# A change to a kernel

A Trainium2 kernel in raw Bass. Each change is traced through the code before it is run; then its result is given, and at the end why.

## The inputs

From the reference program:

~~~python
D_MODEL = 2048
BATCH = 1
SEQ = 256
DEPTH = 1
DEC_BATCH = 8
DEC_SEQ = 8
PAST_LEN = 2048
PAGE_SIZE = 128
N_HEADS = 16
N_KV = 4
HPG = N_HEADS // N_KV
HEAD_DIM = 64
ROPE_DIM = HEAD_DIM // 4
ROPE_THETA = 500000.0
BLOCK = 64
N_SEL = 16
WINDOW = 512
Q_BLOCK = 16
RW_HEADS = 16
RW_HEAD = 64
RW_DIM = RW_HEADS * RW_HEAD
LORA_W = 64
LORA_A = 64
LN_X_EPS = 64e-5
D_FF = 5632
CONV_W = 3
NORM_EPS = 1e-6
ATT_DIM = N_HEADS * HEAD_DIM
KV_COLS = 2 * N_KV * HEAD_DIM
SHIFT_COLS = 3 * RW_DIM + LORA_W + LORA_A
PROJ_SIZES = (ATT_DIM, KV_COLS, KV_COLS, KV_COLS, 3 * N_HEADS, SHIFT_COLS, 2 * D_MODEL)
RWKV_SIZES = (RW_DIM, RW_DIM, RW_DIM, LORA_W, LORA_A)
PROJ_COLS = ATT_DIM + 3 * KV_COLS + 3 * N_HEADS + SHIFT_COLS + 2 * D_MODEL
NEG = -1e30
kernel_name = 'nsa_rwkv7_convffn_hybrid_step'
~~~

The reference program's inputs, by name, type and shape:

~~~text
x_prompt: float32 [1, 256, 2048]
x_sample: float32 [8, 8, 2048]
cache_kv_cmp: float32 [1, 160, 128, 2, 4, 64]
cache_kv_sel: float32 [1, 160, 128, 2, 4, 64]
page_table: int32 [8, 16]
cache_kv_win: float32 [1, 8, 512, 2, 4, 64]
state_wkv: float32 [1, 8, 16, 64, 64]
state_shift: float32 [1, 8, 3200]
state_conv: float32 [1, 8, 2, 11264]
norm1_g: float32 [1, 2048]
w_in: float32 [1, 2048, 9904]
q_gain: float32 [1, 64]
k_gains: float32 [1, 3, 64]
w_cmp: float32 [1, 2, 64, 64]
mu_shift: float32 [1, 3200]
w0: float32 [1, 1024]
w_lora_w: float32 [1, 64, 1024]
a0: float32 [1, 1024]
w_lora_a: float32 [1, 64, 1024]
k_k: float32 [1, 1024]
k_a: float32 [1, 1024]
r_k: float32 [1, 1024]
ln_x_w: float32 [1, 1024]
ln_x_b: float32 [1, 1024]
w_branch_a: float32 [1, 1024, 2048]
w_branch_b: float32 [1, 1024, 2048]
w_out: float32 [1, 2048, 2048]
norm2_g: float32 [1, 2048]
w_up: float32 [1, 2048, 11264]
conv_w: float32 [1, 3, 11264]
conv_b: float32 [1, 11264]
w_down: float32 [1, 5632, 2048]
~~~

## The kernel

This version passes the check below. Parts that the changes do not touch are left out, as marked.

~~~python
from contextlib import ExitStack
import numpy as np
import concourse.bass as bass
from concourse import mybir
F32 = mybir.dt.float32
F32R = mybir.dt.float32r
I32 = mybir.dt.int32
ALU = mybir.AluOpType
ACT = mybir.ActivationFunctionType
AX = mybir.AxisListType
ds = bass.ds
DM = 2048
# ... lines 13 to 34 left out
NT = T + NS
# ... lines 36 to 41 left out
KD = DM // P
# ... lines 43 to 48 left out
RING = KD * NT + 3 * 4096
CONST = {}
def _const_layout():
    at = 0
    for name, n in (("ident", 128), ("halves", 128), ("group", 128), ("fold", 32), ("blocksum", 62), ("rope", 48),
                    ("causal", 256), ("newmask", 8), ("winmask", 8), ("earlier", 1024), ("vis", 16),
                    ("gram", 320), ("eye", 32), ("chunk", 16), ("reset", 320), ("eps", 4), ("ones", 128)):
# ... lines 56 to 59 left out
def shape_constants():
# ... lines 61 to 97 left out
    r = np.ones(320)
# ... lines 99 to 102 left out
    put("ones", np.ones((P, 128)))
# ... lines 104 to 113 left out
        self.sem, self.names, self.cursor = sem, list(names), 0
# ... lines 115 to 118 left out
    def turn(self):
        assert self.cursor == len(self.names), self.names[self.cursor:]
        self.cursor = 0
    def start(self, eng):
        eng.sem_inc(self.sem, 1)
    def at(self, name, turn=0):
# ... lines 125 to 129 left out
        self.eng, self.sem, self.n, self.base, self.before = eng, sem, 0, 0, None
# ... lines 131 to 140 left out
        self.base, self.n, self.before = 0, self.before + self.per * turns, None
class Parts:
    SLOTS, KG, COLS = 4, 4, 256
    def __init__(self, nc, scope, sems, name, granules):
        def sb(part, dt):
            return scope.enter_context(nc.sbuf_tensor(f"{name}_{part}", [P, self.SLOTS, self.KG, self.COLS], dt))
# ... lines 147 to 178 left out
def _layer(nc, a, o, top):
    def sb(name, shape, dt=F32):
        return top.enter_context(nc.sbuf_tensor(name, shape, dt))
# ... lines 182 to 184 left out
    def sem(name):
        s = scope[0].enter_context(nc.semaphore(name))
        if scope[0] is early:
            early_sems.append(s)
        return s
# ... lines 190 to 203 left out
    placed("xT")
    xT = sb("xT", [P, KD, NT])
    oT = sb("oT", [P, 8, NT])
    nH = sb("n_hi", [P, KD, NT], F32R)
# ... lines 208 to 210 left out
    low_dram = nc.dram_tensor("n_lo_kept", (P, KD, NT), F32R, kind="Internal").ap()
    x_kept = nc.dram_tensor("x_kept", (P, KD, NT), F32, kind="Internal").ap()
    att_kept = nc.dram_tensor("att_kept", (P, 8, NT), F32, kind="Internal").ap()
    gate_kept = nc.dram_tensor("gate_kept", (2, KD, P, NT), F32, kind="Internal").ap()
    def low_part(scope, name):
        return scope.enter_context(nc.sbuf_tensor(name, [P, KD, NT], F32R))
    def ring_of(scope, name):
        return scope.enter_context(nc.sbuf_tensor(name, [P, RING], F32))[:, :]
    psum = top.enter_context(nc.psum_tensor("banks", [P, 8, 512], F32))
    bank = [psum[:, i, :] for i in range(8)]
    def const(name, *shape):
        at, n = CONST[name]
        v = cst[:, at:at + n]
        if len(shape) == 2:
            v = v.rearrange("p (a b) -> p a b", b=shape[1])
        if len(shape) == 3:
            v = v.rearrange("p (a b c) -> p a b c", b=shape[1], c=shape[2])
        return v
# ... lines 229 to 245 left out
    ident = const("ident")
# ... lines 247 to 252 left out
    def tile_pair(pe, parts, at, j, banks, nL, cols=(0, 1)):
        parts.ready(pe, at, j)
        for h in cols:
            for kk in range(4):
                k = j % 4 * 4 + kk
                last = three_passes(banks[h][:, 0:NT], parts.hi[:, j % 4, kk, h * P:(h + 1) * P], parts.lo[:, j % 4, kk, h * P:(h + 1) * P],
                                    nH[:, k, :], nL[:, k, :], True, k == 0, k == KD - 1)
        last.then_inc(parts.used, 1)
    def norm_full(dve, k, full, gain, rstd, normed, lowered):
        if k >= 2:
            dve.wait_ge(lowered, k - 1)
        nc.vector.scalar_tensor_tensor(out=full[:, k % 2, :], in0=xT[:, k, :], scalar=vec(gain, k), in1=rstd,
                                       op0=ALU.mult, op1=ALU.mult).then_inc(normed, 1)
    def norm_low(dve, k, full, nL, halved, lowered):
        dve.wait_ge(halved, k + 1)
        nc.vector.tensor_tensor(nL[:, k, :], full[:, k % 2, :], nH[:, k, :].bitcast(F32), ALU.subtract).then_inc(lowered, 1)
    def norm_parts(dve, parts, full, nL, gain, rstd, normed, halved, lowered):
        for k in range(KD + 1):
            if k < KD:
                norm_full(dve, k, full, gain, rstd, normed, lowered)
            if k:
                norm_low(dve, k - 1, full, nL, halved, lowered)
            if k and k % 4 == 0:
                parts.cut(dve, 0, k // 4 - 1)
    def norm_high(act, parts, full, normed, halved):
        for k in range(KD):
# ... lines 279 to 285 left out
    def load_low(eng, nL):
        for q in range(4):
            eng.dma_start(nL[:, 4 * q:4 * q + 4, :], low_dram[:, 4 * q:4 * q + 4, :]).then_inc(low_landed[q], 16)
    products = ExitStack()
    nL = low_part(products, "n_lo_qkv")
    oflat = oT[:, :, :].rearrange("p a b -> p (a b)")
    full1 = oflat[:, 0:2 * NT].rearrange("p (a b) -> p a b", b=NT)
    rstd1 = oflat[:, 2 * NT:3 * NT]
    parts = Parts(nc, products, parts_sems, "qkv", 44)
    scope[0] = early
    def load_and_norm():
        w = Carve(work)
# ... lines 298 to 309 stand in the diff
                sp.dma_start(cst[:, :], a["shape_constants"]).then_inc(const_in, 16)
                for t, (t0, n) in enumerate(TOK):
                    src = a["x_prompt"][0, t0:t0 + n, :] if t < 2 else a["x_sample"].rearrange("b t d -> (b t) d")
                    sp.dma_start(xin[0:n, t, :], src).then_inc(x_in, 16)
                sp.wait_ge(x_in, 48)
                for g in range(4):
                    parts.load(sp, 0, g, a["w_in"].rearrange("l (k p) c -> p (l k) c", p=P)[:, 4 * g:4 * g + 4, 0:256])
            @block.scalar
            def _(act):
# ... lines 319 to 330 left out
                for k in range(KD):
                    act.wait_ge(x_t, k + 1)
                    nc.scalar.copy(xT[:, k, :], bank[k % 4][:, 0:NT]).then_inc(x_got, 1)
                act.wait_ge(summed, 1)
                nc.scalar.activation(rms, bank[4][:, 0:NT], ACT.Sqrt, bias=const("eps")[:, 0:1], scale=1.0 / DM).then_inc(rooted, 1)
            @block.tensor
            def _(pe):
# ... lines 338 to 341 left out
                    nc.tensor.transpose(bank[6][:, 88 * j:88 * j + 88], crow[0:88, j, :], ident[0:88, 0:88])
                nc.tensor.matmul(bank[5][:, 0:256], const("ones")[0:1, :], grow[0:1, :], start=True, stop=True).then_inc(vec_t, 1)
                pe.wait_ge(x_in, 48)
                for k in range(KD):
                    if k >= 4:
                        pe.wait_ge(x_got, k - 3)
# ... lines 348 to 367 stand in the diff
    load_and_norm()
    w = Carve(work)
    pkv = w(3, ATT + 3 * KVC)
    gates = w(3, 48)
    def project_qkv():
# ... lines 373 to 378 left out
        normed, halved, lowered = sem("n1_normed"), sem("n1_halved"), sem("n1_lowered")
        taken, cleared, low_out = sem("qkv_taken"), sem("qkv_cleared"), sem("qkv_low_out")
        norm_sq, rooted, ready, stored = sem("qkv_sq"), sem("qkv_root"), sem("qkv_ready"), sem("qkv_stored")
# ... lines 382 to 386 left out
        with nc.Block() as block:
# ... lines 388 to 417 left out
            def _(pe):
                parts.start_use(pe)
                def turn(c):
                    pe.wait_ge(held, c + 1)
                    if c >= 2:
                        pe.wait_ge(taken, 2 * (c - 1))
                    settled(pe)
                    m = min(P, width(c))
                    for i in range(2 if c < 10 else 1):
                        for t, (t0, n) in enumerate(TOK):
                            out = bank[4 + c % 2][0:n, 256 * t + P * i:256 * t + P * i + m] if t < 2 else bank[6 + c % 2][0:n, P * i:P * i + m]
                            last = nc.tensor.transpose(out, byfeat[0:m, c % 2 * 2 + i, t0:t0 + n], ident[0:m, 0:m])
                    last.then_inc(turned, 1)
                for c in range(NCH):
                    for g in range(4 * c, 4 * c + 4):
                        if g < 4:
                            pe.wait_ge(lowered, 4 * g + 4)
                        if g % 4 == 0 and c >= 2:
                            pe.wait_ge(held, c - 1)
                        if c < 10:
                            tile_pair(pe, parts, 0, g, bank[2 * (c % 2):2 * (c % 2) + 2], nL)
                        else:
                            parts.ready(pe, 0, g)
                            for kk in range(4):
                                k = g % 4 * 4 + kk
                                last = three_passes(bank[0][0:48, 0:NT], parts.hi[:, g % 4, kk, 0:48], parts.lo[:, g % 4, kk, 0:48],
                                                    nH[:, k, :], nL[:, k, :], True, k == 0, k == KD - 1)
# ... lines 445 to 449 left out
            def _(act):
# ... lines 451 to 466 left out
                def root(c):
                    act.wait_ge(norm_sq, NORMED.index(c) + 1)
                    nc.scalar.activation(rt, ss, ACT.Sqrt, bias=const("eps")[:, 0:1], scale=1.0 / HD).then_inc(rooted, 1)
                norm_high(act, parts, full1, normed, halved)
                act.wait_ge(cleared, 1)
# ... lines 472 to 478 left out
                        if c - 2 in NORMED:
                            root(c - 2)
                hold(NCH - 1)
                take(NCH - 2)
                take(NCH - 1)
# ... lines 484 to 493 stand in the diff
                tt = nc.vector.tensor_tensor
                norm_parts(dve, parts, full1, nL, "norm1_g", rstd1, normed, halved, lowered)
                def norm_and_rotate(c):
                    n = NORMED.index(c)
                    dve.wait_ge(taken, 2 * c + 2)
# ... lines 499 to 501 left out
                    dve.wait_ge(rooted, n + 1)
# ... lines 503 to 506 left out
                    cos, sin = (const("rope", 3, 2, 8)[:, :, j:j + 1, :].to_broadcast([P, 3, 4, 8]) for j in range(2))
# ... lines 508 to 534 left out
    def prompt_setup():
# ... lines 536 to 543 left out
        with nc.Block() as block:
# ... lines 545 to 556 left out
            def _(pe):
# ... lines 558 to 575 left out
                for t in range(2):
                    last = nc.tensor.matmul(bank[6][0:NP_BLK, :], const("blocksum")[:, 30 - 2 * t:34 - 2 * t], prod[:, t, :], start=t == 0, stop=t == 1)
# ... lines 578 to 622 left out
    xT_rows = xT[:, :, :].rearrange("p a t -> p (a t)")
# ... lines 624 to 633 left out
        return nc.values_load_multi_w_load_instructions(numbers, engines=[mybir.EngineType.SP], min_val=0, max_val=a["cache_kv_cmp"].shape[1] - 1)[1]
    def load_summed(sp, q, four):
        for j in range(4):
            sp.dma_start(slot[f"c{q}"][:, j:j + 1, :], cmp_[ds(four[j], 1), :, :].rearrange("n t c -> t n c")).then_inc(landed[f"c{q}"], 16)
    def load_selected(sp, i, four):
        for j in range(4):
            sp.dma_start(sel_slot[i % 7][:, j:j + 1, :], sel_[ds(four[j], 1), :, :].rearrange("n t c -> t n c")).then_inc(sel_landed[i % 7], 16)
# ... lines 641 to 643 left out
    def prompt_attention():
# ... lines 645 to 651 left out
        S = v(2, 2, T)
# ... lines 653 to 663 left out
        with nc.Block() as block:
# ... lines 665 to 675 left out
            def _(pe):
# ... lines 677 to 685 left out
                with pe.Fori(0, HPG) as h:
# ... lines 687 to 737 left out
            def _(act):
                AC.start(act)
                with act.Fori(0, HPG) as h:
                    act.wait_ge(PE.sem, PE.before(h))
                    for gp in range(2):
                        AC.done(f"q{gp}", nc.scalar.copy(qs[:, gp:gp + 1, :], qT[:, gp, ds(h, 1), :]))
# ... lines 744 to 768 left out
            def _(dve):
# ... lines 770 to 772 left out
                vis = const("vis", 2, 2, 4)
                with dve.Fori(0, HPG) as h:
# ... lines 775 to 778 left out
                    gv = gates[:, 0:2, :].rearrange("p t (g h c) -> p t g h c", h=HPG, c=3)[:, :, :, ds(h, 1), :].rearrange("p t g a c -> p t g (a c)")
# ... lines 780 to 794 left out
                    def soft(u):
# ... lines 796 to 799 left out
                        m = const("causal")[:, 0:T] if qi else const("causal")[:, P:T]
# ... lines 801 to 808 left out
                    def out(u):
# ... lines 810 to 815 left out
                        dst = orow[:, qi, :].rearrange("p (g h d) -> p g h d", h=HPG, d=HD)[:, 2 * gp + e, ds(h, 1), :].rearrange("p a d -> p (a d)")
# ... lines 817 to 831 left out
    def sample_attention():
# ... lines 833 to 841 left out
        S = v2(PAST + TS)
# ... lines 843 to 848 left out
        summed, sums_got = sem("sa_summed"), sem("sa_sums_got")
# ... lines 850 to 871 left out
        with nc.Block() as block:
            @block.sync
            def _(sp):
# ... lines 875 to 885 left out
                sp.wait_ge(summed, 1)
# ... lines 887 to 889 left out
                for b in range(LAST):
# ... lines 891 to 894 left out
                    if after:
                        sp.wait_ge(summed, b + 2)
# ... lines 897 to 928 left out
            def _(pe):
                PE.start(pe)
                mm, tr = nc.tensor.matmul, nc.tensor.transpose
                def block_sums(b):
                    for n in Q:
                        pe.wait_ge(PL.sem, PL.at(f"m{n}", b))
                        for j in range(4):
                            pg = 4 * n + j
                            last = mm(bank[0][group(j), :], const("blocksum")[:, 30 - 2 * pg:62 - 2 * pg], slot[f"c{n}"][:, j, :], start=n == 0, stop=n == 3)
                    last.then_inc(summed, 1)
                def turn(b, last_one):
# ... lines 940 to 958 left out
                    for gp in range(2):
                        last = mm(bank[7][:, 32 * gp:32 * gp + 32], vsum[:, gp * P:(gp + 1) * P], const("fold"), start=True, stop=True)
# ... lines 961 to 966 left out
                    mm(bank[7][:, 96:128], const("group"), pc[:, 0, :], start=True, stop=True)
# ... lines 968 to 1044 left out
            def _(act):
                AC.start(act)
                def take_sums(b):
                    act.wait_ge(summed, b * 1 + 1)
# ... lines 1049 to 1094 left out
            def _(dve):
# ... lines 1096 to 1098 left out
                def turn(b):
# ... lines 1100 to 1122 left out
                    DV.done("snew", tt(S[:, PAST:], bank[0][:, 0:TS], const("newmask"), ALU.add))
# ... lines 1124 to 1127 left out
                    own(tt(Sw[:, 0:TS], bank[5][:, 0:TS], const("winmask"), ALU.add))
                    own(tt(Sw[:, WIN:], bank[7][:, 128:136], const("newmask"), ALU.add))
# ... lines 1130 to 1147 left out
    nL = overlay("n_lo_shift", "xT", 0, [P, KD, NT])
# ... lines 1149 to 1154 left out
    def project_shift():
# ... lines 1156 to 1168 left out
        with nc.Block() as block:
            @block.sync
            def _(sp):
                sp.dma_start(srow[0:DB, :], a["state_shift"][0]).then_inc(prev_in, 16)
                with sp.Fori(0, 3) as i:
# ... lines 1174 to 1189 left out
                def turn(i, first):
                    for c in range(4):
                        pe.wait_ge(taken, i * 8 + (2 * c + 2))
                        for g in range(4 * c, 4 * c + 4):
                            if first and c == 0:
                                pe.wait_ge(low_landed[g], 16)
                            tile_pair(pe, parts, i * 16, g, bank[2 * (c % 2):2 * (c % 2) + 2], nL)
# ... lines 1197 to 1228 left out
                def turn(i, first):
                    for c in range(4):
                        for g in range(4 * c, 4 * c + 4):
                            parts.round(act, i * 16, g)
                        if c:
                            take_chunk(i, c - 1)
                        elif not first:
                            take_chunk(i - 1, 3)
# ... lines 1237 to 1286 left out
                def turn(i, first):
                    for c in range(4):
                        for g in range(4 * c, 4 * c + 4):
                            parts.cut(dve, i * 16, g)
                        if c:
                            mix_chunk(i, c - 1)
                        elif not first:
                            mix_chunk(i - 1, 3)
# ... lines 1295 to 1336 left out
    def recurrence():
# ... lines 1338 to 1340 left out
        before, to_end = v(NT), v(NT)
# ... lines 1342 to 1355 left out
        S = v2(17, HD)
# ... lines 1357 to 1387 left out
        DV3 = Steps(sem("rw_dve_norm"), ["y", "centred", "squared", "out"])
# ... lines 1389 to 1413 left out
        with nc.Block() as block:
# ... lines 1415 to 1438 left out
                def turn(p, first, final):
                    for n in range(16):
                        gate_load(p, n)
                        if n == 3 and not first:
                            gate_store(p - 1, 3)
                            store(p - 1)
                        if n == 3 and not final:
                            load(p + 1)
                        if n >= 7 and n % 4 == 3:
                            gate_store(p, n // 4 - 1)
# ... lines 1449 to 1461 left out
            def _(pe):
# ... lines 1463 to 1490 left out
                def spread(p):
                    pe.wait_ge(DV3.sem, DV3.at("squared", p))
                    PE3.done("var", mm(bank[6][:, 0:NT], halves, yq, start=True, stop=True))
                    PE3.turn()
                def gate(p, first_piece, n_pieces):
                    for piece in range(first_piece, first_piece + n_pieces):
# ... lines 1497 to 1502 left out
                        last = three_passes(bank[7][:, 0:NT], gate_high[n % 4][:, kk, :], gate_low[n % 4][:, kk, :],
                                            nH[:, k, :], nL[:, k, :], True, k == 0, k == KD - 1)
                        if kk == 3:
                            last.then_inc(gate_used, 1)
                def turn(p, first, final):
                    for e in range(2):
# ... lines 1509 to 1541 left out
                        PE.done(f"n1_{e}", last)
# ... lines 1543 to 1549 left out
                        pe.wait_ge(AC.sem, AC.at(f"n1_{e}", p))
# ... lines 1551 to 1697 left out
            def _(act):
# ... lines 1699 to 1720 left out
                def norm_root(p):
                    act.wait_ge(PE3.sem, PE3.at("var", p))
                    AC3.done("lnroot", nc.scalar.activation(yq, bank[6][:, 0:NT], ACT.Sqrt, bias=const("eps")[:, 1:2], scale=1.0 / HD))
# ... lines 1724 to 1816 left out
                with act.Fori(1, NPAIR - 1) as p:
# ... lines 1818 to 1821 left out
            def _(pool):
# ... lines 1823 to 1828 left out
                def values(p):
                    pool.wait_ge(PE2.sem, PE2.before(p))
                    settled(pool)
                    PL2.done("v", nc.gpsimd.tensor_copy(vP[:, 0:NT], z[:, ds(p + 16, 1), :].rearrange("p a t -> p (a t)")))
# ... lines 1833 to 1837 left out
                def turn(p, final):
                    if not final:
                        values(p + 1)
                    pool.wait_ge(AC2.sem, AC2.at("tm3", p))
                    for e in range(2):
                        h = slice(64 * e, 64 * e + 64)
                        for s_ in range(2):
                            rows_, n, c = (P, 2, 2) if s_ == 0 else (64, 1, 4)
                            m = chunk[0:rows_, 2 * s_:2 * s_ + c].unsqueeze(1).unsqueeze(3).to_broadcast([rows_, n, c, HD])
                            for dst, q in ((Bm, 1), (Vm, 3)):
                                src = tm[0:rows_, q, 2 * s_:2 * s_ + n, h].unsqueeze(2).to_broadcast([rows_, n, c, HD])
                                out = dst[0:rows_, e, 256 * s_:256 * s_ + 256].rearrange("p (j c k) -> p j c k", j=n, c=c)
                                last = nc.gpsimd.tensor_tensor(out, src, m, ALU.mult)
                            PL.done(f"m{s_}_{e}", last)
                    for e in range(2):
                        pool.wait_ge(DV.sem, DV.at(f"gram{e}", p))
                        if e == 1:
                            pool.wait_ge(PE.sem, PE.at("y0", p))
                        for i in range(2):
                            k = 1 + 2 * i
                            m = chunk[:, 6:10].unsqueeze(1).unsqueeze(3).to_broadcast([P, 2, 4, 32])
                            src = GM[:, 0:2, 32 * k:32 * k + 32].unsqueeze(2).to_broadcast([P, 2, 4, 32])
                            nc.gpsimd.tensor_tensor(GMx[:, 0:2, i, :].rearrange("p j (a b) -> p j a b", b=32), src, m, ALU.mult)
                            m = chunk[0:64, 6:8].unsqueeze(2).to_broadcast([64, 2, 32])
                            src = kind(2, k, slice(0, 64)).unsqueeze(1).to_broadcast([64, 2, 32])
                            last = nc.gpsimd.tensor_tensor(GMx[0:64, 2, i, 0:64].rearrange("p (a b) -> p a b", b=32), src, m, ALU.mult)
                        PL.done(f"x{e}", last)
                        gate_lower(p, range(3, 8) if e == 0 else range(8, 16 if final else 19))
                    PL.turn()
                values(0)
                gate_lower(0, range(3))
                with pool.Fori(0, NPAIR - 1) as p:
# ... lines 1870 to 1872 left out
            def _(dve):
# ... lines 1874 to 1878 left out
                def at_pair(x, p):
                    return x[:, ds(p, 1), :].rearrange("p a t -> p (a t)")
                def zt(p, base):
                    return at_pair(z, p + base)
                def pv(name, p):
                    return vecs[:, ds(p + VEC[name][0], 1)]
                def logs(p):
                    own(nc.vector.tensor_scalar(lw, at_pair(decay_in, p), -float(np.exp(-0.5)), None, ALU.mult))
                    own(nc.vector.tensor_tensor_scan(lg, const("reset"), lw, 0.0, ALU.mult, ALU.add))
# ... lines 1888 to 1935 left out
                def turn(p, first, final):
                    for e in range(2):
# ... lines 1938 to 1944 left out
                        DV.done(f"r0_{e}", tt(R, GM[:, :, 0:32], const("eye").unsqueeze(1).to_broadcast([P, 3, 32]), ALU.add))
# ... lines 1946 to 2010 left out
                    DV3.done("squared", tt(yq, yc, yc, ALU.mult))
# ... lines 2012 to 2018 left out
                with dve.Fori(1, NPAIR - 1) as p:
# ... lines 2020 to 2029 left out
    mT = Carve(work, mT_at)(KD, NT)
# ... lines 2031 to 2034 left out
    pr = products.enter_context(nc.sbuf_tensor("gated_rows", [P, 2, 2, NT], F32))
    later = overlay("rows_later", "gated", 0, [P, 24 * P], F32)
    def merge():
# ... lines 2038 to 2046 left out
        with nc.Block() as block:
            @block.sync
            def _(sp):
                with sp.Fori(0, 4) as ii:
                    for u in range(2):
                        for m, s in enumerate(ORDER):
                            for q in range(2):
                                parts.load(sp, ii * 8, 4 * u + 2 * m + q, branch[s][:, 4 * q:4 * q + 4, ds(ii * 512 + u * 256, 256)])
                        sp.wait_ge(merged, ii * 2 + (u + 1))
                        for s in ORDER:
                            rows = gate_kept[s, ds(ii * 4 + 2 * u, 2), :, :].rearrange("a p t -> p a t")
                            sp.dma_start(gate[:, u, s, :, :], rows).then_inc(gate_in[2 * u + s], 16)
            @block.gpsimd
            def _(pool):
                pool.dma_start(oT[:, :, :], att_kept).then_inc(att_in, 16)
                pool.dma_start(xT[:, :, :], x_kept).then_inc(x_in, 16)
                pool.wait_ge(x_in, 16)
            @block.tensor
            def _(pe):
                def turn(ii, first):
                    for u in range(2):
                        pe.wait_ge(merged, ii * 2 + (u + 1))
                        for m, s in enumerate(ORDER):
                            for q in range(2):
                                g = 4 * u + 2 * m + q
                                parts.ready(pe, ii * 8, g)
                                if first and u == 0:
                                    pe.wait_ge(low, 4 * g + 4)
                                for h in range(2):
                                    cols = slice(h * P, (h + 1) * P)
                                    for kk in range(4):
                                        k = 4 * q + kk
                                        last = three_passes(bank[4 * u + 2 * s + h][:, 0:NT], parts.hi[:, g % 4, kk, cols], parts.lo[:, g % 4, kk, cols],
                                                            srcH[s][:, k, :], srcL[s][:, k, :], True, k == 0, k == 7)
                                last.then_inc(parts.used, 1)
                turn(0, True)
                with pe.Fori(1, 4) as ii:
                    turn(ii, False)
            @block.scalar
            def _(act):
                def turn(ii, first):
                    for u in range(2):
                        for m, s in enumerate(ORDER):
                            for q in range(2):
                                if first and u == 0:
                                    if s == 0 and q == 0:
                                        act.wait_ge(att_in, 16)
                                    for k in range(4 * q, 4 * q + 4):
                                        nc.scalar.copy(srcH[s][:, k, :], full[s][:, k, :]).then_inc(high, 1)
                                parts.round(act, ii * 8, 4 * u + 2 * m + q)
                        for s in ORDER:
                            act.wait_ge(gate_in[2 * u + s], ii * 16 + 16)
                            nc.scalar.activation(gate[:, u, s, :, :], gate[:, u, s, :, :], ACT.Sigmoid).then_inc(gated, 1)
                turn(0, True)
                with act.Fori(1, 4) as ii:
                    turn(ii, False)
            @block.vector
            def _(dve):
                dve.sem_inc(merged, 2)
                def gated_sum(ii, u):
                    for m, s in enumerate(ORDER):
                        dve.wait_ge(gated, ii * 4 + (2 * u + m + 1))
                        parts.done(dve, ii * 8, 4 * u + 2 * m + 1)
                        for h in range(2):
                            nc.vector.tensor_tensor(pr[:, s, h, :], gate[:, u, s, h, :], bank[4 * u + 2 * s + h][:, 0:NT], ALU.mult).then_inc(proded, 1)
                    dve.wait_ge(proded, ii * 8 + (4 * u + 4))
                    nc.vector.tensor_tensor(mT[:, ds(ii * 4 + 2 * u, 2), :], pr[:, 0, :, :], pr[:, 1, :, :], ALU.add).then_inc(merged, 1)
                    dve.wait_ge(merged, ii * 2 + (u + 3))
                def turn(ii, first):
                    for u in range(2):
                        for m, s in enumerate(ORDER):
                            for q in range(2):
                                if first and u == 0:
                                    for k in range(4 * q, 4 * q + 4):
                                        dve.wait_ge(high, 8 * m + k + 1)
                                        nc.vector.tensor_tensor(srcL[s][:, k, :], full[s][:, k, :], srcH[s][:, k, :].bitcast(F32), ALU.subtract).then_inc(low, 1)
                                parts.cut(dve, ii * 8, 4 * u + 2 * m + q)
                        if u:
                            gated_sum(ii, 0)
                        elif not first:
                            gated_sum(ii - 1, 1)
                turn(0, True)
                with dve.Fori(1, 4) as ii:
                    turn(ii, False)
                gated_sum(3, 1)
    merge()
    NF = DFF // P
    prev = oflat[:, 0:2 * NF * 2 * DB].rearrange("p (a b) -> p a b", b=2 * DB)
    rstd2 = oflat[:, 2 * NF * 2 * DB:2 * NF * 2 * DB + NT]
    def project_out():
        added = sem("wo_added")
# ... lines 2138 to 2147 stand in the diff
        wv = a["w_out"].rearrange("l (k p) c -> p (l k) c", p=P)
        parts.first = parts_sems["count"]
        parts_sems["count"] += 32
        with nc.Block() as block:
            @block.sync
            def _(sp):
                with sp.Fori(0, 4) as i:
                    for g in range(8):
                        k = g % 4 * 4
                        parts.load(sp, i * 8, g, wv[:, k:k + 4, ds(i * 512 + g // 4 * 256, 256)])
            @block.tensor
            def _(pe):
                def turn(i, first):
                    for u in range(2):
                        pe.wait_ge(added, i * 4 + (2 * u + 2))
                        for q in range(4):
                            g = 4 * u + q
                            parts.ready(pe, i * 8, g)
                            if first and u == 0:
                                pe.wait_ge(low, 4 * q + 4)
                            for h in range(2):
                                cols = slice(h * P, (h + 1) * P)
                                for kk in range(4):
                                    k = 4 * q + kk
                                    last = three_passes(bank[2 * u + h][:, 0:NT], parts.hi[:, g % 4, kk, cols], parts.lo[:, g % 4, kk, cols],
                                                        mH[k], mL[:, k, :], True, k == 0, k == KD - 1)
                            last.then_inc(parts.used, 1)
                turn(0, True)
                with pe.Fori(1, 4) as i:
                    turn(i, False)
                pe.wait_ge(rows_in, 48)
                for g, n in enumerate(GROUPS):
# ... lines 2180 to 2189 stand in the diff
                def add(i, u):
                    parts.done(dve, i * 8, 4 * u + 3)
# ... lines 2192 to 2197 stand in the diff
                            if first and u == 0:
                                for k in range(4 * q, 4 * q + 4):
                                    dve.wait_ge(high, k + 1)
                                    nc.vector.tensor_tensor(mL[:, k, :], mT[:, k, :], mH[k].bitcast(F32), ALU.subtract).then_inc(low, 1)
# ... lines 2202 to 2218 stand in the diff
            def _(act):
                for g, n in enumerate(GROUPS):
                    act.dma_start(rows[g], a["state_conv"].rearrange("l b w c -> (l b w) c")[:, 4096 * g:4096 * g + n * P]).then_inc(rows_in, 16)
                def turn(i, first):
                    for g in range(8):
                        if first and g < 4:
                            for k in range(4 * g, 4 * g + 4):
                                nc.scalar.copy(mH[k], mT[:, k, :]).then_inc(high, 1)
                        parts.round(act, i * 8, g)
                turn(0, True)
                with act.Fori(1, 4) as i:
                    turn(i, False)
# ... lines 2231 to 2237 stand in the diff
    mixer.close()
    nL = sb("n_lo_ffn", [P, KD, NT], F32R)
    parts = Parts(nc, top, parts_sems, "ffn", 0)
    PART = (24, 20)
    gH = sb("g_hi", [P, PART[0], NT], F32R)
# ... lines 2243 to 2249 left out
    trow = oflat[:, 1408:1408 + 1024].rearrange("p (a b) -> p a b", b=512)
    zeroed, normed, halved, lowered = sem("up_zeroed"), sem("n2_normed"), sem("n2_halved"), sem("n2_lowered")
# ... lines 2252 to 2256 left out
    def up_and_conv(i0, i1):
# ... lines 2258 to 2261 left out
        def load(sp, i, g):
            c, k = g // 4, g % 4 * 4
            parts.load(sp, i * 16, g, wv[:, k:k + 4, ds(i * 512 + ((c // 2) * 256 + (c % 2) * DFF), 256)])
# ... lines 2265 to 2268 left out
        with nc.Block() as block:
            @block.sync
            def _(sp):
                for g in range(0 if begin else 4, 16):
                    load(sp, i0, g)
                with sp.Fori(i0 + 1, i1) as i:
# ... lines 2275 to 2280 left out
            def _(pe):
# ... lines 2282 to 2290 left out
                def turn(i, first):
                    for c in range(4):
                        pe.wait_ge(taken, i * 8 + (2 * c + 2))
                        for g in range(4 * c, 4 * c + 4):
                            if begin and first and c == 0:
                                pe.wait_ge(lowered, 4 * g + 4)
                            tile_pair(pe, parts, i * 16, g, bank[2 * (c % 2):2 * (c % 2) + 2], nL)
                        if c == 1 and not first:
                            tails_to_rows(i - 1)
                turn(i0, True)
                with pe.Fori(i0 + 1, i1) as i:
# ... lines 2302 to 2304 left out
            def _(act):
# ... lines 2306 to 2311 left out
                def high_part(i, f):
                    for h in range(2):
                        act.wait_ge(multiplied, i * 4 + (f + h + 1))
                        nc.scalar.copy(gH[:, ds(i * 4 + (f + h - 4 * i0), 1), :], cb[:, h:h + 1, :]).then_inc(high, 1)
                def rows_out(i):
# ... lines 2317 to 2321 left out
                    for s in range(2):
                        cols = ds(i * 512 + s * DFF, 512)
                        act.dma_start(o["conv_prompt"][0, 0, :, cols], trow[0:2, s, :]).then_inc(stored, 16)
                        act.dma_start(o["conv_sample"].rearrange("l b w c -> (l b w) c")[:, cols], trow[2:2 + 2 * DB, s, :]).then_inc(stored, 16)
                def turn(i, first):
                    for c in range(4):
                        for g in range(4 * c, 4 * c + 4) if c or not (begin and first) else ():
                            parts.round(act, i * 16, g)
                        if c:
                            take_chunk(i, c - 1, first)
                        elif not first:
                            take_chunk(i - 1, 3, first)
                        if c == 2 and not first:
                            rows_out(i - 1)
                def take_chunk(i, c, first):
# ... lines 2337 to 2341 left out
                    for g in (2 * c, 2 * c + 1):
# ... lines 2343 to 2346 left out
                        pr = prev[:, ds(i * 4 + (f + v * NF), 1), :].rearrange("p a (b j) -> p (a b) j", j=2)
                        nc.scalar.copy(s[:, :, 0:2], pr)
# ... lines 2349 to 2355 left out
                with act.Fori(i0 + 1, i1) as i:
# ... lines 2357 to 2362 left out
            def _(pool):
# ... lines 2364 to 2366 left out
                with pool.Fori(i0, i1) as i:
# ... lines 2368 to 2378 left out
            def _(dve):
                own = Chain(dve, up_own)
                stt = nc.vector.scalar_tensor_tensor
                if begin:
                    dve.sem_inc(mixed, 4)
                    dve.sem_inc(low, 2)
                    norm_parts(dve, parts, cb, nL, "norm2_g", rstd2, normed, halved, lowered)
                    dve.wait_ge(lowered, KD)
                    dve.wait_ge(zeroed, 1)
                def low_part_of(i, f):
                    for h in range(2):
                        dve.wait_ge(high, i * 4 + (f + h + 1))
                        t = ds(i * 4 + (f + h - 4 * i0), 1)
                        nc.vector.tensor_tensor(gL[:, t, :], cb[:, h:h + 1, :], gH[:, t, :].bitcast(F32), ALU.subtract).then_inc(low, 1)
                def convolve(i, c, first):
# ... lines 2394 to 2398 left out
                    for g in (2 * c, 2 * c + 1):
                        f, v, u = c // 2 * 2 + g % 2, c % 2, g % 4
                        dve.wait_ge(taken, i * 8 + (g + 1 + 4))
                        def tap(j):
                            return conv[:, j, ds(i * 4 + (f + v * NF), 1)]
# ... lines 2404 to 2418 left out
                def turn(i, first):
                    for c in range(4):
                        for g in range(4 * c, 4 * c + 4) if c or not (begin and first) else ():
                            parts.cut(dve, i * 16, g)
                        if c:
                            convolve(i, c - 1, first)
                        elif not first:
                            convolve(i - 1, 3, first)
                turn(i0, True)
                with dve.Fori(i0 + 1, i1) as i:
# ... lines 2429 to 2431 left out
    def down(part, per_turn, turns):
# ... lines 2433 to 2435 left out
        added = sem(f"dn_added{part}")
# ... lines 2437 to 2443 left out
        with nc.Block() as block:
            @block.sync
            def _(sp):
                def load(i, g):
                    k = K0 + g % KG * 4
                    parts.load(sp, i * N, g, w_down[:, k:k + 4, ds(i * (per_turn * 256) + g // KG * 256, 256)])
                for g in range(4, N):
                    load(0, g)
                with sp.Fori(1, turns) as i:
# ... lines 2453 to 2458 left out
            def _(pe):
                if final:
                    pe.sem_inc(rows_t, 4)
                def to_rows(i, c):
                    for h in range(2):
                        pe.wait_ge(added, i * (2 * per_turn) + (2 * c + h + 1 + 4))
# ... lines 2465 to 2468 left out
                def turn(i, first):
                    for c in range(per_turn):
                        pe.wait_ge(added, i * (2 * per_turn) + (2 * c + 2))
                        for q in range(KG):
                            g = c * KG + q
                            parts.ready(pe, i * N, g)
                            for h in range(2):
                                for kk in range(4):
                                    k = 4 * q + kk
                                    cols = slice(h * P, (h + 1) * P)
                                    last = three_passes(bank[2 * (c % 2) + h][:, 0:NT], parts.hi[:, g % 4, kk, cols], parts.lo[:, g % 4, kk, cols],
                                                        gH[:, k, :], gL[:, k, :], True, k == 0, k == 4 * KG - 1)
                            last.then_inc(parts.used, 1)
                        if final:
                            if c:
                                to_rows(i, c - 1)
                            elif not first:
                                to_rows(i - 1, per_turn - 1)
                turn(0, True)
                with pe.Fori(1, turns) as i:
# ... lines 2489 to 2492 left out
            def _(act):
                def out(i, c):
# ... lines 2495 to 2502 left out
                    cols = ds(i * (256 * per_turn) + c * 256, 256)
# ... lines 2504 to 2506 left out
                def turn(i, first):
                    for c in range(per_turn):
                        for g in range(c * KG, (c + 1) * KG):
                            parts.round(act, i * N, g)
                        if final and (c >= 2 or not first):
                            out(i if c >= 2 else i - 1, c - 2 if c >= 2 else per_turn + c - 2)
# ... lines 2513 to 2516 left out
                with act.Fori(1, turns) as i:
# ... lines 2518 to 2523 left out
            def _(dve):
                dve.sem_inc(added, 4)
                def add(i, c):
                    parts.done(dve, i * N, (c + 1) * KG - 1)
                    for h in range(2):
                        x = xT[:, ds(i * (2 * per_turn) + (2 * c + h), 1), :].rearrange("p a t -> p (a t)")
# ... lines 2530 to 2533 left out
                        nc.vector.tensor_tensor(dst, x, bank[2 * (c % 2) + h][:, 0:NT], ALU.add).then_inc(added, 1)
                def turn(i, first):
                    for c in range(per_turn):
                        for g in range(c * KG, (c + 1) * KG):
                            parts.cut(dve, i * N, g)
                        if c:
                            add(i, c - 1)
                        elif not first:
                            add(i - 1, per_turn - 1)
                turn(0, True)
                with dve.Fori(1, turns) as i:
# ... lines 2545 to 2572 left out
~~~

## The check

Each version is built for the chip and then run in the instruction-level simulator with its race detector on. The run must end, and the outputs must be finite and agree with the reference within bounds. A version can fail by a data race, a semaphore race, a deadlock, NaN or inf, wrong values, a read of memory that it has not written, or a refusal by the build. The simulator fills memory that was never written with NaN and refuses most reads of bytes that still belong to an earlier tile.

## Change 1, to the kernel above

~~~diff
--- before.py
+++ after.py
@@ -298,12 +298,12 @@
         xin = w(3, DM)
         vrow = w(P)
         crow = w(4, P)
-        sq = w(2, NT)
+        sq = w(2, 2, NT)
         rms = w(NT)
         grow = w(4 * HD)
         vec_in, x_in = sem("vec_in"), sem("x_in")
         vec_t, vec_got, x_t, x_got = sem("vec_t"), sem("vec_got"), sem("x_t"), sem("x_got")
-        squared, summed, rooted, inverted = (sem(f"n1_{n}") for n in ("squared", "summed", "rooted", "inverted"))
+        squared, paired, summed, rooted, inverted = (sem(f"n1_{n}") for n in ("squared", "paired", "summed", "rooted", "inverted"))
         with nc.Block() as block:
             @block.sync
             def _(sp):
@@ -348,20 +348,23 @@
                     for t, (t0, n) in enumerate(TOK):
                         last = nc.tensor.transpose(bank[k % 4][:, t0:t0 + n], xin[0:n, t, k * P:(k + 1) * P], ident[0:n, 0:n])
                     last.then_inc(x_t, 1)
-                for k in range(KD):
-                    pe.wait_ge(squared, k + 1)
-                    last = nc.tensor.matmul(bank[4][:, 0:NT], const("ones"), sq[:, k % 2, :], start=k == 0, stop=k == KD - 1)
+                for k in range(KD // 2):
+                    pe.wait_ge(paired, k + 1)
+                    last = nc.tensor.matmul(bank[4][:, 0:NT], const("ones"), sq[:, k % 2, 0, :], start=k == 0, stop=k == KD // 2 - 1)
                     last.then_inc(summed_each, 1)
-                pe.wait_ge(summed_each, KD)
+                pe.wait_ge(summed_each, KD // 2)
                 pe.sem_inc(summed, 1)
             @block.vector
             def _(dve):
                 parts.start_split(dve)
-                for k in range(KD):
-                    dve.wait_ge(x_got, k + 1)
+                for k in range(KD // 2):
+                    dve.wait_ge(x_got, 2 * k + 2)
                     if k >= 2:
                         dve.wait_ge(summed_each, k - 1)
-                    nc.vector.tensor_tensor(sq[:, k % 2, :], xT[:, k, :], xT[:, k, :], ALU.mult).then_inc(squared, 1)
+                    both = xT[:, 2 * k:2 * k + 2, :]
+                    nc.vector.tensor_tensor(sq[:, k % 2], both, both, ALU.mult).then_inc(squared, 1)
+                    dve.wait_ge(squared, k + 1)
+                    nc.vector.tensor_tensor(sq[:, k % 2, 0, :], sq[:, k % 2, 0, :], sq[:, k % 2, 1, :], ALU.add).then_inc(paired, 1)
                 dve.wait_ge(rooted, 1)
                 nc.vector.reciprocal(rstd1, rms).then_inc(inverted, 1)
     summed_each = sem("summed_each")
@@ -484,10 +487,13 @@
             @block.gpsimd
             def _(pool):
                 nc.gpsimd.memset(pkv[64:P, 2, :], 0.0).then_inc(cleared, 1)
-                pool.dma_start(x_kept, xT[:, :, :]).then_inc(low_out, 16)
-                pool.wait_ge(lowered, KD)
-                pool.dma_start(low_dram, nL[:, :, :]).then_inc(low_out, 16)
-                pool.wait_ge(low_out, 32)
+                for k in range(KD):
+                    pool.wait_ge(lowered, k + 1)
+                    pool.dma_start(low_dram[:, k:k + 1, :], nL[:, k:k + 1, :]).then_inc(low_out, 16)
+                    pool.wait_ge(low_out, 16 * k + 16)
+                for k in range(KD):
+                    pool.dma_start(x_kept[:, k:k + 1, :], xT[:, k:k + 1, :]).then_inc(low_out, 16)
+                    pool.wait_ge(low_out, 16 * (KD + k) + 16)
             @block.vector
             def _(dve):
                 own = Chain(dve, sem("qkv_dve"))
@@ -2138,10 +2144,12 @@
         squared, summed, rooted, inverted = sem("wo_squared"), sem("wo_summed"), sem("wo_rooted"), sem("wo_inverted")
         rows_in, rows_t, rows_got = sem("up_rows_in"), sem("up_rows_t"), sem("up_rows_got")
         high, low = sem("wo_high"), sem("wo_low")
+        paired, gathered, cleared = sem("wo_paired"), sem("wo_gathered"), sem("wo_cleared")
         rows = [work[0:2 * DB, 7680:11776], work[0:2 * DB, 11776:15872], later[0:2 * DB, :]]
         GROUPS = (32, 32, 24)
         v = Carve(work, 0)
-        sq, rms = v(2, NT), v(NT)
+        rms = v(NT)
+        sq, total = pr[:, 0, :, :], pr[:, 1, 0, :]
         mH_parts = [overlay("m_hi_a", "work", 0, [P, 8, NT]), overlay("m_hi_b", "work", 15872, [P, 8, NT])]
         mH = [mH_parts[k // 8][:, k % 8, :] for k in range(KD)]
         mL = overlay("m_lo", "work", mT_at, [P, KD, NT])
@@ -2180,10 +2188,9 @@
                     for t in range(n):
                         last = nc.tensor.transpose(bank[4 + g][:, 16 * t:16 * t + 16], rows[g][:, t * P:(t + 1) * P], ident[0:2 * DB, 0:2 * DB])
                 last.then_inc(rows_t, 1)
+                pe.wait_ge(gathered, 8)
                 pe.wait_ge(added, KD + 4)
-                for k in range(KD):
-                    pe.wait_ge(squared, k + 1)
-                    nc.tensor.matmul(bank[0][:, 0:NT], const("ones"), sq[:, k % 2, :], start=k == 0, stop=k == KD - 1).then_inc(summed, 1)
+                nc.tensor.matmul(bank[0][:, 0:NT], const("ones"), total, start=True, stop=True).then_inc(summed, 1)
             @block.vector
             def _(dve):
                 dve.sem_inc(added, 4)
@@ -2192,6 +2199,16 @@
                     for h in range(2):
                         x = xT[:, ds(i * 4 + (2 * u + h), 1), :].rearrange("p a t -> p (a t)")
                         nc.vector.tensor_tensor(x, x, bank[2 * u + h][:, 0:NT], ALU.add).then_inc(added, 1)
+                def gather(i, u):
+                    both = xT[:, ds(i * 4 + 2 * u, 2), :]
+                    dve.wait_ge(added, i * 4 + (2 * u + 6))
+                    nc.vector.tensor_tensor(sq, both, both, ALU.mult).then_inc(squared, 1)
+                    dve.wait_ge(squared, i * 2 + (u + 1))
+                    nc.vector.tensor_tensor(sq[:, 0, :], sq[:, 0, :], sq[:, 1, :], ALU.add).then_inc(paired, 1)
+                    dve.wait_ge(paired, i * 2 + (u + 1))
+                    dve.wait_ge(gathered, i * 2 + u)
+                    nc.vector.tensor_tensor(total, total, sq[:, 0, :], ALU.add).then_inc(gathered, 1)
+                    dve.wait_ge(gathered, i * 2 + (u + 1))
                 def turn(i, first):
                     for u in range(2):
                         for q in range(4):
@@ -2202,17 +2219,16 @@
                             parts.cut(dve, i * 8, 4 * u + q)
                         if u:
                             add(i, 0)
+                            gather(i, 0)
                         elif not first:
                             add(i - 1, 1)
-                turn(0, True)
-                with dve.Fori(1, 4) as i:
-                    turn(i, False)
+                            gather(i - 1, 1)
+                nc.vector.memset(total, 0.0).then_inc(cleared, 1)
+                dve.wait_ge(cleared, 1)
+                for i in range(4):
+                    turn(i, i == 0)
                 add(3, 1)
-                dve.wait_ge(added, KD + 4)
-                for k in range(KD):
-                    if k >= 2:
-                        dve.wait_ge(summed, k - 1)
-                    nc.vector.tensor_tensor(sq[:, k % 2, :], xT[:, k, :], xT[:, k, :], ALU.mult).then_inc(squared, 1)
+                gather(3, 1)
                 dve.wait_ge(rooted, 1)
                 nc.vector.reciprocal(rstd2, rms).then_inc(inverted, 1)
             @block.scalar
@@ -2231,7 +2247,7 @@
                 act.wait_ge(rows_t, 1)
                 for g, n in enumerate(GROUPS):
                     nc.scalar.copy(prev[:, 32 * g:32 * g + n, :], bank[4 + g][:, 0:16 * n].rearrange("p (a b) -> p a b", b=16)).then_inc(rows_got, 1)
-                act.wait_ge(summed, KD)
+                act.wait_ge(summed, 1)
                 nc.scalar.activation(rms, bank[0][:, 0:NT], ACT.Sqrt, bias=const("eps")[:, 0:1], scale=1.0 / DM).then_inc(rooted, 1)
     project_out()
     products.close()
~~~

### Trace

1. The hunks in order.
 - `load_and_norm` setup: `sq` grows to `w(2, 2, NT)`, and semaphore `paired` is added.
 - `load_and_norm` tensor and vector: squares are taken two blocks at a time and added in place, with 8 matmuls into `bank[4]` instead of 16.
 - `project_qkv` gpsimd: the two whole-tensor DMAs become 16 slices of `nL`, then 16 slices of `xT`, on `low_out`.
 - `project_out` setup: adds `paired`, `gathered`, `cleared`; `rms` moves to work offset 0, and `sq` and `total` move into `pr`.
 - `project_out` tensor: waits `gathered` at 8, then one matmul of `total` into `bank[0]`.
 - `project_out` vector: new `gather`, a memset of `total`, the `Fori` becomes a Python loop, and the final squaring loop goes.
 - `project_out` scalar: waits `summed` at 1.

2. Setup of `load_and_norm`. T is 256 and NS is 8·8 = 64, so NT = 320. The carve sums to 6144 + 128 + 512 + 1280 + 320 + 256 = 8640 floats. `work` is used up to at least 15872 elsewhere, so it fits. `summed_each` is made after the function and before the call, as before.

3. Squares in `load_and_norm`.
 - k=0: `x_got` at 2 covers xT blocks 0 and 1. The multiply fills slot 0, `squared` reaches 1 and is waited, and the add writes half 0 with `paired` at 1.
 - The tensor engine waits `paired` 1 and reads half 0 of slot 0.
 - k=2: `summed_each` at 1 says matmul 0 is done. That matmul followed `paired` 1, so the earlier add's read of half 1 is finished too.
 - k=7: `x_got` at 16 and `summed_each` at 6, which is matmul 5 on slot 1.
 - The last wait is `summed_each` 8 of 8 increments. The group starts at k=0 and stops at k=7, and 320 columns stay in one bank. All of it closes.

4. Could the Pool slices read early or leave a store open? Slice k waits `lowered` at k+1, which `norm_low` increments in block order. Each DMA is followed by a wait at its own full count, 16 up to 256 and then 272 up to 512, so no two share the count in flight. The source and destination are both F32R, or both F32, so there is no cast. xT was finished in the previous block. The final wait at 512 holds this engine until both kept tensors have landed. Nothing printed waits on `low_out` elsewhere.

5. Counts in `project_out`.
 - `added` starts at 4. `add(0,0)` brings it to 6 and `gather(0,0)` waits 6.
 - `add(0,1)` brings it to 8 and `gather(0,1)` waits 0 + 2 + 6 = 8.
 - `add(3,1)` gives 20, and `gather(3,1)` waits 12 + 8 = 20 = KD + 4.
 - `squared` and `paired` run 1 to 8. `gathered` is waited at 0 first and ends at 8, which the tensor engine waits for.
 - The memset is waited through `cleared` before the first read of `total`. `turn(i, i == 0)` gives the same trips as before.
 - The transposes before the `gathered` wait need only `rows_in`, which does not depend on the vector engine. No cycle appears.

6. Who else owns the bytes of `pr` while `gather` runs? The row buffers printed are `rows = [work[0:2 * DB, 7680:11776], work[0:2 * DB, 11776:15872], later[0:2 * DB, :]]`, and `later = overlay("rows_later", "gated", 0, [P, 24 * P], F32)`. So `later` spans 3072 floats from the start of `gated`. The merge block uses `gate[:, u, s, :, :]` with u and s each 0..1 and two blocks of NT, which is 2·2·2·320 = 2560 floats. The overlay therefore runs 512 floats past `gated`. The line just before it allocates `pr` as `"gated_rows", [P, 2, 2, NT]`. The lines declaring `gated` are left out, but the name order and the dead state of `pr` after merging fit `pr` as the tensor that takes the overhang. Before the change nothing in `project_out` used `pr`, so the overhang was harmless.

7. Under that layout, `sq = pr[:, 0, :, :]` is floats 0..639 of `pr`. The overhang covers floats 0..511, so all of half 0 and 192 floats of half 1, on partitions 0..15 since 2·DB = 16. `total` begins at float 640 and is clear of it.

8. Is the clash ordered?
 - The scalar queue starts `act.dma_start(rows[g], ...)` with n = 24 for g=2, so 3072 columns are written, the last 512 into `sq`.
 - That DMA increments `rows_in`, and the only printed waiter is `pe.wait_ge(rows_in, 48)`, after all the product turns.
 - The vector engine's first `gather(0,0)` waits `added`, `squared`, `paired`, `gathered` and `parts` counts. The weight loads and rounding behind those start on other DMAs, and none waits for `rows_in`. The Trainium skill's DMA page says that only the full completion count shows data landed, and issue order is no substitute. So the DMA write and the vector write to `sq` have nothing between them.
 - On the reading side, the transposes of `rows[2]` for t = 20..23 read columns 2560..3071 while `gather(3,1)` may be writing `sq`. The tensor engine waits `gathered` only after those transposes, and `gather` does not wait `rows_t`. That is a second unordered pair.

9. Values would suffer as well: seven earlier `gather` calls overwrite state_conv rows that are transposed later. A slow DMA would instead corrupt the squares. The race comes ahead of any output comparison.

10. `rms` at work 0 overlays `m_hi_a`, but it is written after `summed` 1. That follows `added` at 20 and so every matmul that read `mH`. The new matmul into `bank[0]` follows the same wait, so the vector reads of that bank are done.

11. Forecast: the normalisation and Pool changes hold, and the counts agree. Moving `sq` into `pr` most likely puts it under the tail of `rows_later`, with unordered accesses from a DMA and from the tensor engine. A data race is expected first, and wrong values would be the consequence. The remaining doubt is the unseen placement of `gated`.

Verdict before the run: it fails with a data race (chance of passing: 12 in 100).

### Result

The version failed with a data race.

~~~text
RaceCondition: Single-core race (core 0)
WRITE(gated_rows) without proper synchronization with prior op WRITE(rows_later_20392) that updates up_rows_in to 48, but this WRITE only waited on up_rows_in >= 0. The prior op is SDMA packets on HWDGE queue of Activation (qActDynamicHW) engines 0,1,2,3,4,5,6,7,8,9,10,11,12,13,14,15 (#18 on engine 0).
Prior Instruction I-22062 : ACT DMACopy out=[dt.float32@rows_later_20392_set:[[3072, 16], [1, 3072]]] in=[dt.float32@state_conv_set+8192:[[11264, 16], [1, 3072]]] queue=qActDynamicHW mode=Copy oob_is_err=True cce_op=AluOpType.bypass single_packet=False ant_dge_precooked=True  update:S[up_rows_in]+=16
Current Instruction I-21924 : DVE TensorTensor wait:S[wo_added]>=6 out=[dt.float32@gated_rows_set:[[1280, 128], [1, 640]]] in=[dt.float32@xT_set:[[5120, 128], [1, 640]], dt.float32@xT_set:[[5120, 128], [1, 640]]] op=AluOpType.mult  update:S[wo_squared]++1
~~~

## Trying a fix

Steps 6 to 8 found it: `rows_later`, 3072 floats on 16 partitions, runs past `gated` into `gated_rows`, where the first `gather` squares into 640 floats after waiting only `wo_added` at 6, unordered with the DMA that raises `up_rows_in` to 48.

~~~diff
--- before.py
+++ after.py
@@ -2150,5 +2150,5 @@
         v = Carve(work, 0)
         rms = v(NT)
-        sq, total = pr[:, 0, :, :], pr[:, 1, 0, :]
+        sq, total = pr[:, 1, :, :], rstd2
         mH_parts = [overlay("m_hi_a", "work", 0, [P, 8, NT]), overlay("m_hi_b", "work", 15872, [P, 8, NT])]
         mH = [mH_parts[k // 8][:, k % 8, :] for k in range(KD)]
~~~

The overhang is likely 512 floats, while `sq` now fills floats 640 to 1279 of `pr`. `rstd2` takes floats 1408 to 1727 of `oflat`, just past `prev`, within the 2560 of `oT`. Its final write follows `rooted`, hence the matmul that reads `total`. No count changes. The risks are an unseen user of that part of `oT` and a fault in the unrolled vector loop that the race hid; both look small. Chance of passing: 86 in 100.

The patched version passed the check.

The pass bears out that the new writes to `sq` no longer fall on the bytes of `rows_later`; no order between the two was added. The patched version was not run on a chip. The patch cures the fault by moving `sq` off the shared bytes; it adds no wait and gives up no part of the change. The overhang of 512 floats rests on left-out lines.

## Why change 1 failed

The deciding rule, from the message, is that a write must be ordered after an earlier DMA write to the same bytes. The Trainium skill's DMA page adds that only the full count shows landed data. Before the change `sq` was `v(2, NT)` in `work`, and `project_out` never touched `pr`.

A chip would be harmed (not run): squares can overwrite `state_conv` rows awaiting transpose, or the DMA can overwrite squares.

The trace in hindsight. The forecast was right for the right cause, and steps 6 to 8 decided it.

Step 9 is false in "seven earlier `gather` calls". In `turn`, the cuts for u = 1 precede `gather(i, 0)`, so nothing printed orders `gather(3,0)` ahead of the transposes: six calls come earlier, and `gather(3,0)` is unordered like `gather(3,1)`. This assumes that `parts.ready`, left out, waits for the cuts.

Step 6 rested on the left-out declaration of `gated`; the message settles that the two tensors meet. The second pair in step 8, transposes against `gather`, has the same overlap. The patched version has neither, since `sq` starts at float 640 of `pr`, past the overhang.

Step 4 is false in "so there is no cast" for the `nL` slices. The Trainium skill's DMA page counts any DMA to a float32r destination as a cast, which the Pool queue may do, so the build accepts it and the verdict does not change.

To carry over. When scratch moves into a tensor that looks dead, add up the extent of every overlay placed on its neighbours, and check what orders every read and write through an overhang, by a DMA or by an engine, against the new accesses to the same bytes.
